# A change to a kernel

A Trainium2 kernel in Tile. Each change is traced through the code before it is run; then its result is given, and at the end why.

## The inputs

From the reference program:

~~~python
D_MODEL = 1024
BATCH = 1
SEQ = 256
DEPTH = 2
N_META = 16
HG_HEADS = 8
HG_DK = 128
HG_DV = D_MODEL // HG_HEADS
HG_DIM_K = HG_HEADS * HG_DK
HG_DIM_V = HG_HEADS * HG_DV
CHUNK = 16
PAD_FRONT = (-N_META) % CHUNK
CONV_DIM = D_MODEL
CONV_WIDTH = 31
D_FF = 2816
N_EXPERTS = 8
TOP_K = 2
D_FF_EXPERT = 3584
N_DENSE = (DEPTH + 1) // 2
N_MOE = DEPTH // 2
DN_ALPHA = (2 * DEPTH) ** 0.25
DN_BETA = (8 * DEPTH) ** -0.25
LN_EPS = 1e-5
RMS_EPS = 1e-6
OFF_Q = 0
OFF_F = OFF_Q + HG_DIM_K
OFF_I = OFF_F + HG_DIM_K
OFF_OG = OFF_I + HG_DIM_V
OFF_CV = OFF_OG + HG_DIM_V
OFF_CG = OFF_CV + CONV_DIM
OFF_GA = OFF_CG + CONV_DIM
OFF_GB = OFF_GA + D_MODEL
IN_COLS = OFF_GB + D_MODEL
kernel_name = "hgrn2_conformer_gated_moe_deepnorm"
~~~

The reference program's inputs, by name, type and shape:

~~~text
x: float32 [1, 256, 1024]
meta_tokens: float32 [16, 1024]
ln_in_g: float32 [1024]
ln_in_b: float32 [1024]
w_in: float32 [2, 1024, 8192]
lower_bounds: float32 [2, 1024]
hg_norm_g: float32 [2, 1024]
w_hg_out: float32 [2, 1024, 1024]
conv_w: float32 [2, 31, 1024]
conv_b: float32 [2, 1024]
conv_ln_g: float32 [2, 1024]
conv_ln_b: float32 [2, 1024]
w_conv_out: float32 [2, 1024, 1024]
w_out: float32 [2, 1024, 1024]
ln1_g: float32 [2, 1024]
ln1_b: float32 [2, 1024]
ffn_w_gate: float32 [1, 1024, 2816]
ffn_w_up: float32 [1, 1024, 2816]
ffn_w_down: float32 [1, 2816, 1024]
moe_router: float32 [1, 1024, 8]
moe_w_gate: float32 [1, 8, 1024, 3584]
moe_w_up: float32 [1, 8, 1024, 3584]
moe_w_down: float32 [1, 8, 3584, 1024]
ln2_g: float32 [2, 1024]
ln2_b: float32 [2, 1024]
~~~

## The kernel

This version passes the check below. Parts that the changes do not touch are left out, as marked.

~~~python
from contextlib import ExitStack
import concourse.bass as bass
import concourse.tile as tile
from concourse import mybir
from concourse.masks import make_identity
F32 = mybir.dt.float32
F32R = mybir.dt.float32r
I32 = mybir.dt.int32
U8 = mybir.dt.uint8
AF = mybir.ActivationFunctionType
ALU = mybir.AluOpType
AX = mybir.AxisListType
PSUM = bass.MemoryType.PSUM
P = 128
D = 1024
KB = D // P
NM = 16
S = 256
T = NM + S
NH = 8
TAPS = 31
PADL = TAPS - 1
FF = 2816
NE = 8
FFE = 3584
ALPHA = 4.0 ** 0.25
LN_EPS = 1e-5
# ... lines 28 to 33 stand in the diff
MID = 3
BP = (2, 3, 3, 4)
ORD = (0, 0), (0, 1), (1, 0)
FIRST = NE - 1
ORDER = [0, 2, 3, 4, 5, 6, 7]
WIDE = [0] * 21 + [1] * 21
G23, GSL, GW = (0, 4), (2, 3), (3, 1)
LATE = 3
CUT = 768
WARM = 22, 4, 11, 14, 13
VECS = ["lower_bounds", "hg_norm_g", "conv_b", "conv_ln_g", "conv_ln_b",
        "ln1_g", "ln1_b", "ln2_g", "ln2_b"]
def f32(ap):
    return ap.bitcast(F32)
class Halves:
    def __init__(self, tiles):
        self.t = tiles
    def blk(self, b, lo=0, hi=None):
        t = self.t[b // 4]
        return t[:, b % 4, lo:t.shape[2] if hi is None else hi]
# ... lines 54 to 65 left out
class Tables:
    LOG, SIG, SILU = "natural_log_exp_and_others", "sigmoid_and_others", "silu_and_others"
    SETS = {AF.Exp: (LOG,), AF.Ln: (LOG,), AF.Sigmoid: (SIG,), AF.Silu: (SILU,), AF.Tanh: (SILU, SIG)}
# ... lines 69 to 75 left out
    def activation(self, out, in_, func, **k):
        self.need(func)
        return self.eng.activation(out, in_, func, **k)
class Trunk:
    def __init__(self, ctx, tc, I, out):
        self.ctx, self.tc, self.nc, self.I, self.out = ctx, tc, tc.nc, I, out
# ... lines 82 to 85 left out
        self.hs = pool("halves", 17)
# ... lines 87 to 90 left out
        self.ps = pool("psum", 3, space=PSUM)
# ... lines 92 to 94 left out
        self.stream, self.fill, self.pend = [], [], []
        self.t_pe = self.t_dve = 0.0
        self.V = Priced(self.nc.vector, self)
        self.A = Tables(self.nc.scalar)
    def name(self, s="t"):
        self.n += 1
        return f"{s}{self.n}"
    def half(self, n, dt=F32, nm="hs", k=4):
        return self.hs.tile([P, k, n], dt, tag="hs", name=self.name(nm))
    def wide(self, n):
        return self.hs.tile([P, 4, n], F32, tag="wide", name=self.name("wide"), bufs=2)
    def halves(self, n, dt=F32, nm="hs"):
        return Halves([self.half(n, dt, nm), self.half(n, dt, nm)])
    def tmp(self, shape, dt=F32):
        return self.tp.tile(shape, dt, tag="tmp", name=self.name("tmp"))
    def mm(self, shape=(P, 512)):
        return self.ps.tile(list(shape), F32, tag="mm", name=self.name("mm"))
    def ca(self, shape=(P, 512)):
        return self.pc.tile(list(shape), F32, tag="ca", name=self.name("ca"))
    def st(self, shape=(P, 512)):
        return self.pst.tile(list(shape), F32, tag="st", name=self.name("st"))
    def warm(self, n):
        ps = self.ca((P, P))
        for _ in range(n):
# ... lines 119 to 121 left out
    def pump(self):
        for _ in range(1 if self.fill else 2):
            if self.stream:
                try:
                    next(self.stream[0])
                except StopIteration:
                    self.stream.pop(0)
        self.t_dve = max(self.t_dve, self.t_pe - 6.0)
        while self.fill and self.t_dve < self.t_pe - 2.0:
            try:
                next(self.fill[0])
            except StopIteration:
                self.fill.pop(0)
    def drain(self):
        while self.stream:
            try:
                next(self.stream[0])
            except StopIteration:
                self.stream.pop(0)
    def finish_fill(self):
        while self.fill:
            try:
                next(self.fill[0])
            except StopIteration:
                self.fill.pop(0)
    def flush(self):
        pend, self.pend = self.pend, []
        for f in pend:
            f()
    def split_half(self, hi, lo, src):
        self.A.activation(hi, src, AF.Copy, scale=0.5)
        self.V.scalar_tensor_tensor(lo, src, 0.5, f32(hi), op0=ALU.mult, op1=ALU.subtract)
    def split(self, hi, lo, src, eng=None):
        self.A.activation(hi, src, AF.Copy)
        (eng or self.V).tensor_tensor(lo, src, f32(hi), op=ALU.subtract)
    def plan(self):
        I = self.I
        u = []
        def piece(w, a, b, c0):
            u.append(w[a:b, c0:c0 + CW].rearrange("(k p) n -> p k n", p=P))
# ... lines 162 to 168 left out
        def layer(l):
            wi = I["w_in"][l]
            mat = {n: (wi, i * D) for i, n in enumerate(["Q", "F", "I", "OG", "CV", "CG", "GA", "GB"])}
            mat["CO"], mat["HO"], mat["WO"] = [(I[n][l], 0) for n in ("w_conv_out", "w_hg_out", "w_out")]
            at = lambda n, j: (mat[n][0], mat[n][1] + j * CW)
# ... lines 174 to 177 left out
            while order:
                if order[0] in (("CG", 0), ("CO", 0)):
                    both(at(*order.pop(0)), at(*order.pop(0)))
# ... lines 181 to 197 left out
    def load_ahead(self, upto):
        while len(self.loaded) < min(upto, len(self.units)):
            src = self.units[len(self.loaded)]
            src = src() if callable(src) else src
            if self.in_hs(len(self.loaded)):
                t = self.hs.tile([P, GR], F32, tag="hs", name=self.name("raw"))
# ... lines 204 to 220 left out
            hi = self.wp.tile([P, GR], F32R, tag="whi", name=self.name("whi"))
            lo = self.wp.tile([P, GR], F32R, tag="wlo", name=self.name("wlo"))
# ... lines 223 to 241 left out
    def take(self, n):
        i = self.used
        self.used += n
        self.prep(self.used)
        return [(hi[:, k, :], lo[:, k, :]) for hi, lo in self.ready[i:i + n] for k in range(hi.shape[1])]
    def gemm(self, x, lo, n, evac, psums=None, start=True, stop=True, kmap=None, kouter=False, before=None):
# ... lines 248 to 251 left out
        ps = psums or [self.mm((P, n)) for _ in range(2)]
        its = [(i, c) for i in range(k) for c in range(2)] if kouter else [(i, c) for c in range(2) for i in range(k)]
        for j, (i, c) in enumerate(its):
# ... lines 255 to 258 left out
            first, last = start and i == 0, stop and i == k - 1
# ... lines 260 to 271 left out
    def gemm_both(self, x, n, evacs, other, before=None):
        nc = self.nc
        ps = [[f((P, n)) for _ in range(2)] for f in (self.mm, other)]
        for i in range(KB):
# ... lines 276 to 280 left out
            for part, y in ORD:
                for u in range(2):
                    for c in range(2):
                        first, last = i == 0 and (part, y) == ORD[0], i == KB - 1 and (part, y) == ORD[2]
# ... lines 285 to 294 left out
    def consts(self):
        nc, cp, I = self.nc, self.cp, self.I
        self.ident = cp.tile([P, P], F32, name="ident")
# ... lines 298 to 306 left out
        nc.gpsimd.iota(a, pattern=[[1, P]], base=0, channel_multiplier=0)
        nc.gpsimd.iota(b, pattern=[[0, P]], base=0, channel_multiplier=1)
# ... lines 309 to 326 left out
    def params(self):
        nc, cp, I = self.nc, self.cp, self.I
        first = self.tmp([2 * KB, P])
        for i, nm in enumerate(("ln_in_g", "ln_in_b")):
            nc.scalar.dma_start(first[i * KB:(i + 1) * KB], I[nm].rearrange("(b p) -> b p", p=P))
        raw = self.hs.tile([P, 5, P], F32, tag="hs", name="params")
# ... lines 333 to 404 left out
        nc, I = self.nc, self.I
# ... lines 406 to 408 left out
            t = self.hs.tile([P, D], F32, tag="hs", name=self.name("xt"))
# ... lines 410 to 417 left out
        (last, _, k), (t0, _, _), (t1, _, _) = self.xt
# ... lines 419 to 425 left out
        self.A.activation(t0, t0, AF.Identity, scale=rs0, bias=nm)
# ... lines 427 to 430 left out
        pt = self.st()
# ... lines 432 to 451 left out
    def norm_sums(self, s, r, first, eng=None):
# ... lines 453 to 472 left out
        self.A.activation(v, v, AF.Ln, bias=self.eps[:, 0:1])
        self.A.activation(rs, v, AF.Exp, scale=-0.5)
# ... lines 475 to 481 left out
    def post_norm(self, r, s, g, b):
# ... lines 483 to 502 left out
        self.A.activation(v, v, AF.Ln, bias=self.eps[:, 0:1])
        self.A.activation(rs, v, AF.Exp, scale=-0.5)
        for i in range(1, ahead):
            shift(i)
        low = []
# ... lines 508 to 525 left out
        self.A.activation(r.blk(i), f32(h[0].blk(i)), AF.Copy, scale=ALPHA)
# ... lines 527 to 529 left out
        self.V.tensor_tensor(x, x, ps, op=ALU.add)
        if b < KB - 1:
            self.norm_sums(s, x, b == 0)
    def conv(self, l, u, ready, s, t0, n, out):
        nc = self.nc
        cw = self.cw[l]
        for j in range(4):
# ... lines 537 to 540 left out
            for tap in range(TAPS):
                for c in range(2):
                    b = 2 * j + c
                    src = u.blk(b, t0 + tap, t0 + tap + n)
# ... lines 545 to 555 left out
        for _ in range(2):
# ... lines 557 to 573 left out
    def forget(self, l, j, f, k):
        def evac(i, ps):
            ff, kk = f[:, (2 * j + i) % 4, :], k[:, (2 * j + i) % 4, :]
            self.A.activation(ff, ps, AF.Sigmoid)
            self.A.activation(kk, ps, AF.Sigmoid, scale=-1.0)
            if l:
                lb, om = self.lb[:, 2 * j + i:2 * j + i + 1], self.omlb[:, 2 * j + i:2 * j + i + 1]
                self.A.activation(ff, ff, AF.Identity, scale=om, bias=lb)
                self.A.activation(kk, kk, AF.Copy, scale=om)
        return evac
    def values(self, i, ps, j):
# ... lines 585 to 588 left out
        def turn():
            pt = self.ca()
            for b in range(2):
                nc.tensor.transpose(pt[:, b * P:(b + 1) * P], self.vals[i][:, b * P:(b + 1) * P], self.ident)
            self.A.activation(self.v[:, :, 2 * j + i, :], pt[:, :S].rearrange("p (b v) -> p b v", b=2), AF.Copy)
            if a == 3:
                self.pend.append(turn_tail)
# ... lines 596 to 600 left out
    def attention(self, hf, f, k, q):
# ... lines 602 to 604 left out
        banks = {}
# ... lines 606 to 609 left out
        def products(h, r=1):
            b = banks[h, r] = []
            p = self.ca()
            n = P - h if h >= 8 else P
            at = 0
            for w in (slice(0, P), slice(P, S)):
                d = p[:n, at:at + 2 * P].rearrange("p (a n) -> p a n", a=4)
                qw = runs(q, w, h, r)
                for i in range(4):
                    nc.tensor.matmul(d[:, i, :], k[:, i, w.start:w.start + n], qw[:, i], start=True, stop=True)
                at += 2 * P
                b.append(d)
                self.t_pe += 0.8
            if h <= 8:
                d = self.ca((P, 2 * NM))[:4 * NM]
                nc.tensor.matmul(d, kt.rearrange("p a t -> p (a t)"), runs(q, slice(S, T), h, r), start=True, stop=True)
                b.append(d.rearrange("p (a n) -> p a n", a=4))
                self.t_pe += 0.2
# ... lines 628 to 642 left out
        def join(h):
            def parts(x):
# ... lines 645 to 649 left out
            last = lambda x: x[:, :, h - 1:h] if h <= 8 else x[:, :, :, h - 1:h]
            (fl, fr), (kl, _), (_, qr) = parts(f), parts(k), parts(q)
            fl, fr = last(fl), last(fr)
# ... lines 653 to 675 left out
        hs = (1, 2, 4, 8, 16, 32, 64)
        even, odd = [lambda x, r=r: x.rearrange("p a (m r) -> p a m r", r=2)[:, :, :, r] for r in range(2)]
        def times(x, y):
            V.tensor_tensor(x, x, y, op=ALU.mult)
# ... lines 680 to 730 left out
    def mixer(self, l, h, before=None, residual=None):
# ... lines 732 to 742 left out
        sg = {}
# ... lines 744 to 827 left out
    def ffn(self, h):
# ... lines 829 to 832 left out
        hid = Halves(gh), Halves(gl)
# ... lines 834 to 867 left out
    def spread_rows(self, *names):
# ... lines 869 to 874 left out
        def part(r, dst):
# ... lines 876 to 881 left out
    def router_weights(self):
# ... lines 883 to 887 left out
        part = cp.tile([P, 2, NE], F32, name="rwp")
# ... lines 889 to 898 left out
        res += [self.hs.tile([P, D], F32, tag="wide", name=self.name("res"), bufs=2) for _ in range(2)]
# ... lines 900 to 908 left out
    def out_proj1(self, mx, res):
        nc = self.nc
        st = self.cp.tile([P, 2, 4, 6], F32, name="st1")
        lt = [self.st((P, NE)) for _ in range(2)]
        self.logit = self.cp.tile([P, 2, NE], F32, name="logit")
        def logits(j):
            pt = self.ca((P, 2, 2, P))
            for i in range(2):
                for tt in range(2):
                    k = 2 * j + i
                    nc.tensor.transpose(pt[:, i, tt, :], res[tt][:, k * P:(k + 1) * P], self.ident)
            t = self.tmp([P, 2, S])
            self.A.activation(t, pt.rearrange("p i t n -> p i (t n)"), AF.Copy)
            def f():
                for i in range(2):
                    k = 2 * j + i
                    for tt in range(2):
                        nc.tensor.matmul(lt[tt], t[:, i, tt * P:(tt + 1) * P], self.rw[:, 0, k, :], start=k == 0, stop=k == KB - 1)
            return f
        late = []
        for j in range(4):
            w = self.take(2)
            ps = [self.mm((P, CW)) for _ in range(2)]
            def products(k, tt):
                a = mx[0].blk(k, tt * P, (tt + 1) * P), mx[1].blk(k, tt * P, (tt + 1) * P)
                nc.tensor.matmul(ps[tt], a[0], w[k][0], start=k == 0, stop=False)
                nc.tensor.matmul(ps[tt], a[0], w[k][1], start=False, stop=False)
                nc.tensor.matmul(ps[tt], a[1], w[k][0], start=False, stop=k == KB - 1)
            if j == 0:
                for k in range(KB):
                    for tt in range(2):
                        products(k, tt)
            for tt in range(2):
                for k in range(KB if j else 0):
                    products(k, tt)
                v = res[tt][:, j * CW:(j + 1) * CW]
                nc.vector.tensor_tensor(v, ps[tt], v, op=ALU.add)
                nc.vector.bn_stats(st[:, tt, j, :], v)
                if tt == 0:
                    self.flush()
                    self.prep(self.used + SPLIT - 2)
                    if j:
                        late.append(logits(j - 1))
                elif late:
                    late.pop()()
# ... lines 954 to 957 left out
        for tt in range(2):
            nc.vector.bn_aggr(mv[:, tt], st[:, tt].rearrange("p c s -> p (c s)"))
        self.A.activation(rs, mv[:, :, 1], AF.Ln, bias=self.eps[:, 0:1])
        self.A.activation(rs, rs, AF.Exp, scale=-0.5)
# ... lines 962 to 965 left out
        w, z = slice(0, CUT), slice(CUT, D)
        def centre(tt, c):
            v.scalar_tensor_tensor(res[tt][:, c], res[tt][:, c], mv[:, tt, 0:1], g[:, c], op0=ALU.subtract, op1=ALU.mult)
        def scale(tt, c):
            v.scalar_tensor_tensor(res[tt][:, c], res[tt][:, c], rs[:, tt:tt + 1], b[:, c], op0=ALU.mult, op1=ALU.add)
# ... lines 971 to 973 left out
        centre(1, slice(0, D))
# ... lines 975 to 977 left out
        nc.gpsimd.tensor_tensor(res[0][:, w], res[0][:, w], b[:, w], op=ALU.add)
        for tt in range(2):
            lg = self.logit[:, tt]
            v.scalar_tensor_tensor(lg, lt[tt], rs[:, tt:tt + 1], self.rsum[:, 1], op0=ALU.mult, op1=ALU.add)
            v.scalar_tensor_tensor(lg, self.rsum[:, 0], nm[:, tt:tt + 1], lg, op0=ALU.mult, op1=ALU.add)
        self.affine = [lambda: scale(1, slice(0, D)), lambda: (centre(0, z), scale(0, z))]
        return res
    def moe_consts(self):
        nc, cp, I = self.nc, self.cp, self.I
        self.iota = cp.tile([P, 2 * P], F32, name="iota")
        nc.gpsimd.iota(self.iota, pattern=[[1, 2 * P]], base=0, channel_multiplier=0, allow_small_or_imprecise_dtypes=True)
        self.fold = cp.tile([P, SLIM], F32, name="fold")
        for i in range(2):
            nc.vector.tensor_copy(self.fold[i * SLIM:(i + 1) * SLIM], self.ident[i * SLIM:(i + 1) * SLIM, i * SLIM:(i + 1) * SLIM])
        self.count_all, self.count_before = [cp.tile([P, P], F32R, name=nm) for nm in ("count_all", "count_before")]
        t = self.tmp([P, P])
# ... lines 994 to 1002 left out
        self.rt = cp.tile([P, KB, NE], F32, name="rt")
        nc.gpsimd.dma_start(self.rt, I["moe_router"][0].rearrange("(k p) e -> p k e", p=P))
    def rank(self, out, x):
        v = self.nc.vector
        n = x.shape[1]
        sh = [P, n, NE, NE]
        gt, eq = self.tmp(sh), self.tmp(sh)
        xj, xe = x[:, :, None, :].to_broadcast(sh), x[:, :, :, None].to_broadcast(sh)
        v.tensor_tensor(eq, xj, xe, op=ALU.is_equal)
        v.tensor_tensor(gt, xj, xe, op=ALU.is_gt)
        v.tensor_tensor(eq, eq, self.tie[:, None].to_broadcast(sh), op=ALU.mult)
        v.tensor_tensor(gt, gt, eq, op=ALU.add)
        v.tensor_reduce(out, gt, axis=AX.X, op=ALU.add)
    def route(self):
        nc, cp = self.nc, self.cp
        v = nc.vector
        small = lambda nm, sh, dt=F32: cp.tile(sh, dt, name=nm)
# ... lines 1020 to 1022 left out
        nt, pp = self.st((P, 1, NE)), self.ca((P, 2, NE))
# ... lines 1024 to 1030 left out
        key, self.key = small("key", [P, 2, NE]), small("keyp", [P, 2, NE])
        v.scalar_tensor_tensor(key, pp, 1.0, f32(sel), op0=ALU.add, op1=ALU.mult)
        v.tensor_scalar(key, key, -1.0, None, op0=ALU.add)
        cnt = small("cnt", [P, 1, NE])
        at = small("at", [P, NE, NE])
        def sorted_by_count(out, x):
            n = x.shape[1]
            t = self.tmp([P, n, NE, NE])
            v.tensor_tensor(t, at[:, None].to_broadcast([P, n, NE, NE]), x[:, :, None, :].to_broadcast([P, n, NE, NE]),
                            op=ALU.mult)
            v.tensor_reduce(out, t, axis=AX.X, op=ALU.add)
        by, er = small("by", [P, 1, NE]), small("er", [P, 1, NE])
        ei, n = small("ei", [P, 2, NE]), small("ein", [P, 2, NE], I32)
        self.index, self.expert, self.count = n[:, 0], {}, n[:, 1]
        def ranks():
            v.tensor_copy(cnt, nt)
            v.tensor_copy(by, cnt)
            v.memset(by[:, :, FIRST:FIRST + 1], 2.0 * S)
            self.rank(er, by)
        def experts():
            v.tensor_tensor(at, er.to_broadcast([P, NE, NE]), self.iota[:, :NE, None].to_broadcast([P, NE, NE]), op=ALU.is_equal)
            sorted_by_count(ei[:, 0:1], self.iota[:, None, :NE])
            sorted_by_count(ei[:, 1:2], cnt)
            v.tensor_copy(n, ei)
        order = [ranks, experts, lambda: sorted_by_count(self.key, key), lambda: self.overflow(ei[:, 1])]
        exps, rest = self.gates(lg, f32(sel), sorted_by_count)
        self.exps, self.late = exps, [*order, rest]
# ... lines 1058 to 1069 stand in the diff
        mx, ex, sm = small("mx", [P, 2]), small("ex", [P, 2, NE]), small("sm", [P, 2])
        self.gate = small("gatep", [P, 2, NE])
        def exps():
            v.tensor_reduce(mx, lg, axis=AX.X, op=ALU.max)
            v.tensor_tensor(ex, lg, mx[:, :, None].to_broadcast([P, 2, NE]), op=ALU.subtract)
            self.A.activation(ex, ex, AF.Exp)
            self.A.need(AF.Silu)
        def rest():
            v.tensor_tensor(ex, ex, sel, op=ALU.mult)
            v.tensor_reduce(sm, ex, axis=AX.X, op=ALU.add)
            v.reciprocal(sm, sm)
            v.tensor_tensor(ex, ex, sm[:, :, None].to_broadcast([P, 2, NE]), op=ALU.mult)
            sorted_by_count(self.gate, ex)
# ... lines 1083 to 1090 left out
    def moe_units(self, seq):
        I = self.I
        def piece(kind, p, g, h):
            e = self.expert_of(p)
            e = bass.ds(e, 1) if p else slice(e, e + 1)
            if kind == "d":
                r = (4 * g + h) * P
                src = I["moe_w_down"][0, e, r:r + P, :]
            else:
                src = I["moe_w_gate" if kind == "g" else "moe_w_up"][0, e, 2 * h * P:(2 * h + 2) * P, g * 512:(g + 1) * 512]
            return src.rearrange("e (k p) n -> p (e k) n", p=P)
        return [lambda a=(kind, p, g, h): piece(*a) for kind, p, g in seq for h in range(4)]
    @staticmethod
    def moe_seq(positions, wide=(), last=None):
        extra = [(kind, 1, g) for g in range(G) for kind in "gud"]
        wide = list(wide)
        seq = []
        for p in positions:
            for g in range(G):
                seq += [("g", p, g), ("u", p, g)]
                if g and (p != last or g < G - LATE):
                    seq.append(("d", p, g - 1))
                for _ in range(wide.pop(0) if wide else 0):
                    seq.append(extra.pop(0))
            seq += [("d", p, g) for g in range(G - 1 if p != last else G - LATE - 1, G)]
        return seq
# ... lines 1117 to 1126 stand in the diff
        n = len(ps)
        per = D // (n * P)
        xs, box = {}, {"left": KB}
        def slice_(k):
            def f():
                if k % per == 0:
                    xs[k // per] = self.hs.tile([P, per, n, P], F32R, tag="hs", name=self.name("xg"))
                oh = box["oh"]
                pt = self.ca((P, n, 2, SLIM))
                for part in range(2):
                    for tt in range(2):
                        nc.tensor.matmul(pt[:, :, part, :], self.parts[part][tt][:, k * P:(k + 1) * P],
                                         oh[:, tt], start=tt == 0, stop=tt == 1)
                dst = xs[k // per][:, k % per].rearrange("p n (a s) -> p n a s", a=2)
                def evac():
                    box["left"] -= 1
                    if k % 2:
                        self.A.activation(dst, pt, AF.Copy)
                    else:
                        nc.vector.tensor_copy(dst, pt)
                self.pend.append(evac)
                if now:
                    self.flush()
            return f
        for i, p in enumerate(ps):
            self.x[p] = [lambda k, i=i: xs[k // per][:, k % per, i, :], box, i]
        todo = [lambda: box.update(oh=self.one_hot(ps, key, SLIM))] + [slice_(k) for k in range(KB)]
# ... lines 1154 to 1156 left out
        else:
            self.tasks += todo
    def gather(self, ps, key, width, now=False, first=None):
        nc = self.nc
        n = len(ps) * width
        per = D // width
        xs, box = {}, {"left": KB}
        def tiles():
            box["oh"] = self.one_hot(ps, key, width)
            for p in ps:
                for part in range(2):
                    for j in range(KB // per):
                        xs[p, part, j] = self.hs.tile([P, per, width], F32R, tag="hs", name=self.name("xg"))
            if first:
                first()
        def slice_(kk, part):
            def f():
                src, oh = self.parts[part], box["oh"]
                pt = self.ca((P, 2, len(ps), width))
                for i in range(2):
                    k = 2 * kk + i
                    for tt in range(2):
                        nc.tensor.matmul(pt[:, i], src[tt][:, k * P:(k + 1) * P], oh[:, tt], start=tt == 0, stop=tt == 1)
                def evac():
                    box["left"] -= 1
                    for i, p in enumerate(ps):
                        dst = xs[p, part, 2 * kk // per][:, 2 * kk % per:2 * kk % per + 2, :]
                        if part:
                            self.A.activation(dst, pt[:, :, i], AF.Copy)
                        else:
                            nc.vector.tensor_copy(dst, pt[:, :, i])
                self.pend.append(evac)
                if now:
                    self.flush()
            return f
        for i, p in enumerate(ps):
            self.x[p] = [[lambda k, part=part, p=p: xs[p, part, k // per][:, k % per, :] for part in range(2)], box, i]
        todo = [tiles] + [slice_(kk, part) for part in range(2) for kk in range(4)]
        if now:
            for f in todo:
# ... lines 1197 to 1268 stand in the diff
        for s, y in zip(self.sum, ys):
            for c in range(2):
                w = s[:, c * 512:(c + 1) * 512]
                if g == 0:
                    self.A.activation(w, y[c], AF.Copy)
                else:
                    self.nc.vector.tensor_tensor(w, w, y[c], op=ALU.add)
# ... lines 1276 to 1316 stand in the diff
            return
        s = self.sg[p]
        def turn():
            pt = self.ca((P, 2, 4, SLIM))
            for j, x in enumerate((s, t)):
                for i in range(4):
# ... lines 1323 to 1329 stand in the diff
                self.hid[p, g] = fs
            self.pend.append(act)
        self.pend2.append(turn)
    def turned(self, oh, i, m, keep=False):
        x = f32(oh[:, :, i])
        box = []
        if oh.shape[3] == SLIM:
            t = self.tmp([P, 2, 2, SLIM])
            self.nc.vector.tensor_copy(t, x[:, :, None, :].to_broadcast([P, 2, 2, SLIM]))
            x = t.rearrange("p t a s -> p t (a s)")
        def turn():
            box.append(self.four(F32R)[:, :m * 2 * P].rearrange("p (m t s) -> p m t s", m=m, t=2) if keep else
                       self.tmp([P, m, 2, P], F32R))
            pt = self.ca((P, m, 2, P))
            for j in range(m):
                for tt in range(2):
                    self.nc.tensor.transpose(pt[:, j, tt, :], x[:, tt, j * P:(j + 1) * P], self.ident)
            self.pend.append(lambda: self.A.activation(box[0], pt, AF.Copy))
        return box, turn
    def turn_ahead(self, p):
        _, box, i = self.x[p]
        self.ot[p], turn = self.turned(box["oh"], i, 1, True)
        self.tasks.append(turn)
    def finish(self, p):
        nc = self.nc
        ys = self.y.pop(p)
        _, box, i = self.x[p]
        oh = box["oh"]
        width = oh.shape[3]
        parts = []
        for y in ys:
            yh, yl = [self.hs.tile([P, D], F32R, tag="hs", name=self.name("ys")) if self.y_hs or len(ys) == 2 else self.four(F32R)
                      for _ in range(2)]
            for c in range(2):
                w = slice(c * 512, (c + 1) * 512)
                self.split(yh[:, w], yl[:, w], y[c])
            parts.append((yh, yl))
        m = len(ys)
        if p in self.ot:
            ot, todo = self.ot.pop(p), []
        else:
            ot, turn = self.turned(oh, i, m)
            todo = [turn]
        def back(tt, c):
            def f():
                w = slice(c * 512, (c + 1) * 512)
                z = self.ca((P, 512))
                k = 0
                for j in range(m):
                    for part in parts[j]:
                        nc.tensor.matmul(z, ot[0][:, j, tt, :], part[:, w], start=k == 0, stop=k == 2 * m - 1)
                        k += 1
                a = self.acc[tt][:, w]
                self.pend.append(lambda: nc.vector.scalar_tensor_tensor(a, z, self.gate[:, tt, p:p + 1], a,
                                                                        op0=ALU.mult, op1=ALU.add))
            return f
        work = todo + [back(tt, c) for tt in range(2) for c in range(2)]
        self.tasks = self.tasks + work if p == 1 else work + self.tasks
    def second(self):
        late, self.pend2 = self.pend2, []
# ... lines 1390 to 1395 stand in the diff
            while self.x[p][1]["left"]:
                if self.pend:
                    self.flush()
                else:
                    self.tasks.pop(0)()
            self.moe_item(kind, p, g, p in wide, p in slim)
            self.second()
            for i in range(4 if n < ahead else 1):
                if self.tasks:
                    if i:
                        self.flush()
                    self.tasks.pop(0)()
                    if n < ahead:
                        self.flush()
        while self.pend or self.pend2 or self.tasks:
            self.flush()
            self.second()
            if self.tasks:
                self.tasks.pop(0)()
    def moe(self, ht):
        nc = self.nc
        self.x, self.y, self.hid, self.sg, self.tasks, self.pend2, self.acc = {}, {}, {}, {}, [], [], ht
        late = []
        self.prep(self.used + SPLIT, late)
        key = self.route()
        slim = range(4, NE)
        seq = self.moe_seq(ORDER, WIDE, ORDER[-1])
        hh, hl = [[self.hs.tile([P, D], F32R, tag="hs", name=self.name("hp")) for _ in range(2)] for _ in range(2)]
        self.A.activation(hh[1], ht[1], AF.Copy)
        w, z = slice(0, CUT), slice(CUT, D)
        def rest():
            self.A.activation(hh[0][:, w], ht[0][:, w], AF.Copy)
            self.affine[1]()
            self.A.activation(hh[0][:, z], ht[0][:, z], AF.Copy)
            low = lambda eng, tt, c: eng.tensor_tensor(hl[tt][:, c], ht[tt][:, c], f32(hh[tt][:, c]), op=ALU.subtract)
            low(nc.vector, 1, slice(0, D))
            low(nc.gpsimd, 0, w)
            low(nc.vector, 0, z)
            self.exps()
            for f in late:
                f()
        self.parts = hh, hl
        self.gather([0], key, CAP, True, rest)
        self.tasks += [lambda tt=tt: self.A.activation(ht[tt], ht[tt], AF.Copy, scale=ALPHA) for tt in range(2)]
        self.ot, self.y_hs = {}, False
        self.units += self.moe_units(seq[21:])
# ... lines 1442 to 1448 stand in the diff
        self.last_stats(ht)
    def moe_rest(self, ht):
        nc = self.nc
        self.sum, self.sg, self.x, self.y = None, {}, {}, {}
# ... lines 1453 to 1459 stand in the diff
                        self.y_hs = p > 2
                        n = nc.values_load(self.count[0:1, p:p + 1], min_val=0, max_val=S)
# ... lines 1462 to 1468 stand in the diff
                            self.gather_slim([p], key2, now=True)
                            self.moe_run(seq, {}, slim=[p])
            self.A.need(AF.Ln)
            self.last_stats(ht)
        with self.tc.manual_schedule():
            self.last_norm(ht)
    def last_stats(self, r):
        for tt in range(2):
            for c in range(2):
                self.nc.vector.bn_stats(self.stats[:, tt, c], r[tt][:, c * 512:(c + 1) * 512])
    def last_norm(self, r):
        nc, V = self.nc, self.nc.vector
        mv, rs, nm = self.moments
        g, b = self.gb["ln2_g"], self.gb["ln2_b"]
        for tt in range(2):
            V.bn_aggr(mv[:, tt], self.stats[:, tt, 0:2].rearrange("p c s -> p (c s)"))
        self.A.activation(rs, mv[:, :, 1], AF.Ln, bias=self.eps[:, 0:1])
        self.A.activation(rs, rs, AF.Exp, scale=-0.5)
        w, z = slice(0, CUT), slice(CUT, D)
        for tt in range(2):
# ... lines 1489 to 1494 left out
            nc.gpsimd.tensor_tensor(r[tt][:, z], r[tt][:, z], b[:, z], op=ALU.add)
            V.scalar_tensor_tensor(r[tt][:, w], r[tt][:, w], rs[:, tt:tt + 1], b[:, w], op0=ALU.mult, op1=ALU.add)
            nc.sync.dma_start(out[:, w], r[tt][:, w])
            nc.sync.dma_start(out[:, z], r[tt][:, z])
    def setup(self):
        for _ in range(3):
# ... lines 1501 to 1506 left out
        for _ in range(4):
            yield
        total()
    def run(self):
# ... lines 1511 to 1519 left out
        with self.tc.manual_schedule():
# ... lines 1521 to 1533 left out
            def before(i):
                if i + 2 <= KB:
                    block(i + 2)
            self.stream.append(self.setup())
# ... lines 1538 to 1544 left out
        self.mp = self.ctx.enter_context(self.tc.tile_pool(name="moe", bufs=2))
# ... lines 1546 to 1556 left out
def kernel(**inputs):
# ... lines 1558 to 1562 left out
    for name in _INS:
        a = np.ascontiguousarray(inputs[name])
        arrays[f"in_{name}_dram"] = a
        aps[name] = nc.dram_tensor(f"in_{name}_dram", a.shape, mybir.dt.from_np(a.dtype), kind="ExternalInput").ap()
    out = nc.dram_tensor("out_0_dram", (1, S, D), F32, kind="ExternalOutput").ap()
# ... lines 1568 to 1571 left out
~~~

## The check

Each version is built for the chip and then run in the instruction-level simulator with its race detector on. The run must end, and the outputs must be finite and agree with the reference within bounds. A version can fail by a data race, a semaphore race, a deadlock, NaN or inf, wrong values, a read of memory that it has not written, or a refusal by the build. The simulator fills memory that was never written with NaN and refuses most reads of bytes that still belong to an earlier tile. Tile gives a tile its slot at its first write; tiles of one tag take their slots in the order in which the code first writes them, while other ready work may be reordered; a deadlock over slots is found when the kernel is built. The race detector takes semaphore waits and drains, with what follows from them, as order. Queue order serves between TensorE's matmuls and transposes, except in the row-tile case below; on another engine it does not order a compute instruction's write after an earlier compute instruction's read, whatever the distance. It also counts as data races, when nothing orders them, two engines on one PSUM bank and 32-partition quadrant, reads included; two matmuls from different row tiles of one tiling mode into one bank and quadrant; and two Pool instructions in which different Q7 cores both read or both write the same 16 partitions, the cores being counted from each operand's start partition. A wait on an engine's compute instruction covers its earlier compute instructions. Most reads of SBUF or PSUM bytes last written under another tensor's name are refused, padding included.

## Change 1, to the kernel above

~~~diff
--- before.py
+++ after.py
@@ -28,6 +28,7 @@
 RMS_EPS = 1e-6
 G = FFE // 512
 CW, CAP, SLIM, GR = 256, 128, 64, 1024
+FULL, SECOND = CAP + SLIM, "second"
 RAW, SPLIT, DENSE = 6, 6, 244
 AHEAD, EXTRA, END = DENSE + 6, 6, 340
 PIECES = DENSE + 8 * 12 * G
@@ -1058,12 +1059,12 @@
         return key[:, :, FIRST:FIRST + 1]
     def overflow(self, count):
         v = self.nc.vector
-        t = self.tmp([P, 3])
+        t = self.tmp([P, 4])
         self.over = self.cp.tile([P, 1], I32, name="over")
-        for j, (p, cap) in enumerate(((0, CAP), (2, CAP), (4, SLIM))):
+        for j, (p, cap) in enumerate(((0, CAP), (1, FULL), (2, CAP), (4, SLIM))):
             v.tensor_scalar(t[:, j:j + 1], count[:, p:p + 1], -float(cap), 0.0, op0=ALU.add, op1=ALU.max)
-        v.tensor_tensor(t[:, 0:1], t[:, 0:1], t[:, 1:2], op=ALU.add)
-        v.tensor_tensor(self.over, t[:, 0:1], t[:, 2:3], op=ALU.add)
+        v.tensor_tensor(t[:, 0:2], t[:, 0:2], t[:, 2:4], op=ALU.add)
+        v.tensor_tensor(self.over, t[:, 0:1], t[:, 1:2], op=ALU.add)
     def gates(self, lg, sel, sorted_by_count):
         nc, v = self.nc, self.nc.vector
         small = lambda nm, sh: self.cp.tile(sh, F32, name=nm)
@@ -1117,10 +1118,12 @@
     def one_hot(self, ps, key, width):
         n = len(ps)
         oh = self.mp.tile([P, 2, n, width], F32R, tag="oh", name=self.name("oh"), bufs=3)
-        sh = [P, n, width]
+        parts = [(0, FULL, 0), (FULL, width, CAP)] if width > CAP else [(0, width, 0)]
         for tt in range(2):
-            self.nc.vector.tensor_tensor(oh[:, tt], self.iota[:, None, :width].to_broadcast(sh),
-                                         key[:, tt, ps[0]:ps[-1] + 1, None].to_broadcast(sh), op=ALU.is_equal)
+            for a, b, c in parts:
+                sh = [P, n, b - a]
+                self.nc.vector.tensor_tensor(oh[:, tt, :, a:b], self.iota[:, None, c:c + b - a].to_broadcast(sh),
+                                             key[:, tt, ps[0]:ps[-1] + 1, None].to_broadcast(sh), op=ALU.is_equal)
         return oh
     def gather_slim(self, ps, key, now=False):
         nc = self.nc
@@ -1197,72 +1200,94 @@
                 f()
         else:
             self.tasks += todo
+    def gather_lanes(self, p, key):
+        nc = self.nc
+        xs, box = {}, {"left": KB}
+        def tiles():
+            box["oh"] = self.one_hot([p], key, 2 * CAP)
+            for part in (0, 1, SECOND):
+                xs[part] = self.hs.tile([P, KB, P], F32R, tag="hs", name=self.name("xg"))
+        def slice_(kk, part):
+            def f():
+                src, oh = self.parts[part], box["oh"]
+                pt = self.ca((P, 2, 2 * CAP))
+                for i in range(2):
+                    k = 2 * kk + i
+                    for tt in range(2):
+                        nc.tensor.matmul(pt[:, i], src[tt][:, k * P:(k + 1) * P], oh[:, tt, 0], start=tt == 0, stop=tt == 1)
+                def evac():
+                    box["left"] -= 1
+                    b = slice(2 * kk, 2 * kk + 2)
+                    a = slice(part * SLIM, (part + 1) * SLIM)
+                    for dst, v in ((xs[part][:, b], pt[:, :, :CAP]), (xs[SECOND][:, b, a], pt[:, :, CAP:FULL])):
+                        if part:
+                            self.A.activation(dst, v, AF.Copy)
+                        else:
+                            nc.vector.tensor_copy(dst, v)
+                self.pend.append(evac)
+            return f
+        self.x[p] = [[lambda k, part=part: xs[part][:, k, :] for part in range(2)], box, 0]
+        self.x[SECOND] = [lambda k: xs[SECOND][:, k, :], box, 0]
+        self.tasks += [tiles] + [slice_(kk, part) for part in range(2) for kk in range(4)]
     def moe_item(self, kind, p, g, wide, slim):
         nc = self.nc
+        lanes = [(p, False), (SECOND, True)] if wide else [(p, slim)]
         if kind == "d" and wide:
             self.y[p] = [[self.ca((P, 512)) for _ in range(2)], [self.mm((P, 512)) for _ in range(2)]]
         elif kind == "d" and g == 0:
             self.y[p] = [[self.st((P, 512)) for _ in range(2)]]
-        while kind == "d" and (p, g) not in self.hid:
+        while kind == "d" and any((q, g) not in self.hid for q, _ in lanes):
             self.flush()
             self.second()
         if kind != "d":
-            x = self.x[p][0]
-            banks = [self.mm((P, 512)) for _ in range(2 if wide else 1)]
-        if kind == "d":
-            f = self.hid.pop((p, g))
+            banks = [self.mm((P, 512)) for _ in lanes]
+        else:
+            hid = [self.hid.pop((q, g)) for q, _ in lanes]
         near = kind == "d" and p != NE - 1 and g == G - 2 and not wide
         for h in range(4):
-            w = self.take(1)
+            (whi, wlo), *more = self.take(1)
             if kind == "d":
-                whi, wlo = w[0]
-                for j, y in enumerate(self.y[p]):
-                    for c in range(2):
-                        cc = slice(c * 512, (c + 1) * 512)
-                        if slim:
-                            nc.tensor.matmul(y[c], f[:, h], whi[:, cc], start=h + g == 0, stop=False)
-                            nc.tensor.matmul(y[c], f[:, h], wlo[:, cc], start=False, stop=h == 3 and g == G - 1)
-                            continue
-                        a, b = [x[:, h, j * P:(j + 1) * P] for x in f]
-                        first, last = h == 0 and (wide or g == 0), h == 3 and (wide or g == G - 1)
-                        nc.tensor.matmul(y[c], a, whi[:, cc], start=first, stop=False)
-                        nc.tensor.matmul(y[c], a, wlo[:, cc], start=False, stop=False)
-                        nc.tensor.matmul(y[c], b, whi[:, cc], start=False, stop=last)
+                first, last = h == 0 and (wide or g == 0), h == 3 and (wide or g == G - 1)
+                for c in range(2):
+                    cc = slice(c * 512, (c + 1) * 512)
+                    high, low = [], []
+                    for (_, thin), y, f in zip(lanes, self.y[p], hid):
+                        high += [(y[c], f[:, h])] if thin else [(y[c], f[0][:, h]), (y[c], f[1][:, h])]
+                        low += [(y[c], f[:, h] if thin else f[0][:, h])]
+                    self.products(high, low, whi[:, cc], wlo[:, cc], first, last)
             else:
-                for j in range(4 if wide else 1):
-                    for i, (whi, wlo) in enumerate(w):
-                        first, last = h == 0 and i == 0, h == 3 and i == 1
-                        if slim:
-                            nc.tensor.matmul(banks[0], x(2 * h + i), whi, start=first, stop=False)
-                            nc.tensor.matmul(banks[0], x(2 * h + i), wlo, start=False, stop=last)
-                            continue
-                        a, b = x[0](2 * h + i), x[1](2 * h + i)
-                        if wide:
-                            dst = banks[j // 2][:, (j % 2) * CW:(j % 2 + 1) * CW]
-                            cc = slice(j * P, (j + 1) * P)
-                            first = first and j % 2 == 0
-                            nc.tensor.matmul(dst, whi[:, cc], a, start=first, stop=False, skip_group_check=True)
-                            nc.tensor.matmul(dst, whi[:, cc], b, start=False, stop=False, skip_group_check=True)
-                            nc.tensor.matmul(dst, wlo[:, cc], a, start=False, stop=last, skip_group_check=True)
-                        else:
-                            nc.tensor.matmul(banks[0], a, whi, start=first, stop=False)
-                            nc.tensor.matmul(banks[0], b, whi, start=False, stop=False)
-                            nc.tensor.matmul(banks[0], a, wlo, start=False, stop=last)
+                for i, (whi, wlo) in enumerate([(whi, wlo), *more]):
+                    high, low = [], []
+                    for (q, thin), d in zip(lanes, banks):
+                        x, k = self.x[q][0], 2 * h + i
+                        high += [(d, x(k))] if thin else [(d, x[0](k)), (d, x[1](k))]
+                        low += [(d, x(k) if thin else x[0](k))]
+                    self.products(high, low, whi, wlo, h == 0 and i == 0, h == 3 and i == 1)
             if h in ((0, 2) if near else (1,)):
                 self.flush()
             if near and h == 1:
                 self.second()
             self.prep(self.used + SPLIT - 1)
-        if slim and kind != "d":
-            self.pend.append(lambda: self.fold_parts(kind, p, g, banks[0]))
-        elif kind == "g":
-            self.pend.append(lambda: self.silu(p, g, banks))
-        elif kind == "u":
-            self.pend.append(lambda: self.times(p, g, banks, wide))
-        elif wide:
-            self.pend.append(lambda: self.gain(p, g, self.y[p]))
-        elif g == G - 1:
-            self.pend.append(lambda: self.finish(p))
+        if kind == "d":
+            if wide:
+                self.pend.append(lambda: self.gain(p, g, self.y[p]))
+            elif g == G - 1:
+                self.pend.append(lambda: self.finish(p))
+            return
+        for (q, thin), d in zip(lanes, banks):
+            if thin:
+                self.pend.append(lambda q=q, d=d: self.fold_parts(kind, q, g, d))
+            elif kind == "g":
+                self.pend.append(lambda q=q, d=d: self.silu(q, g, d))
+            else:
+                self.pend.append(lambda q=q, d=d: self.times(q, g, d))
+    def products(self, high, low, whi, wlo, first, last):
+        seen = []
+        for d, x in high:
+            self.nc.tensor.matmul(d, x, whi, start=first and not any(d is e for e in seen), stop=False)
+            seen.append(d)
+        for d, x in low:
+            self.nc.tensor.matmul(d, x, wlo, start=False, stop=last)
     def gain(self, p, g, ys):
         if g == 0:
             self.sum = [self.four(F32) for _ in ys]
@@ -1276,41 +1301,37 @@
         if g == G - 1:
             self.y[p] = [[s[:, c * 512:(c + 1) * 512] for c in range(2)] for s in self.sum]
             self.finish(p)
-    def silu(self, p, g, banks):
-        t = self.four(F32) if len(banks) == 2 else self.tmp([P, 512])
-        for i, b in enumerate(banks):
-            self.A.activation(t[:, i * 512:(i + 1) * 512], b, AF.Silu)
+    def silu(self, p, g, bank):
+        t = self.lane_tmp(p)
+        self.A.activation(t, bank, AF.Silu)
         self.sg[p] = t
+    def lane_tmp(self, p):
+        if p == SECOND:
+            return self.shared[:, 512:]
+        if not (p == 1 and self.lanes):
+            return self.tmp([P, 512])
+        self.shared = self.four(F32)
+        return self.shared[:, :512]
     def four(self, dt):
         return self.mp.tile([P, D], dt, tag="four", name=self.name("four"), bufs=6)
-    def times(self, p, g, banks, wide):
-        nc = self.nc
-        if wide:
-            f = self.four(F32)
-            for i, b in enumerate(banks):
-                nc.vector.tensor_tensor(f[:, i * 512:(i + 1) * 512], self.sg[p][:, i * 512:(i + 1) * 512], b, op=ALU.mult)
-            fh, fl = [self.hs.tile([P, 4, CW], F32R, tag="hs", name=self.name("fw")) for _ in range(2)]
+    def times(self, p, g, bank):
+        nc = self.nc
+        f = self.lane_tmp(p)
+        nc.vector.tensor_tensor(f, self.sg[p], bank, op=ALU.mult)
+        fs = self.hs.tile([P, 2, 4, P], F32R, tag="hs", name=self.name("fs"))
+        fh, fl = fs[:, 0], fs[:, 1]
+        def turn():
+            pt = self.ca((P, 4, P))
+            for i in range(4):
+                nc.tensor.transpose(pt[:, i, :], f[:, i * P:(i + 1) * P], self.ident)
             def split():
-                self.split(fh, fl, f.rearrange("p (b n) -> p b n", b=4))
+                self.split(fh, fl, pt)
                 self.hid[p, g] = fh, fl
-            self.pend2.append(split)
-        else:
-            f = self.tmp([P, 512])
-            nc.vector.tensor_tensor(f, self.sg[p], banks[0], op=ALU.mult)
-            fs = self.hs.tile([P, 2, 4, P], F32R, tag="hs", name=self.name("fs"))
-            fh, fl = fs[:, 0], fs[:, 1]
-            def turn():
-                pt = self.ca((P, 4, P))
-                for i in range(4):
-                    nc.tensor.transpose(pt[:, i, :], f[:, i * P:(i + 1) * P], self.ident)
-                def split():
-                    self.split(fh, fl, pt)
-                    self.hid[p, g] = fh, fl
-                self.pend.append(split)
-            self.pend2.append(turn)
+            self.pend.append(split)
+        self.pend2.append(turn)
     def fold_parts(self, kind, p, g, bank):
         nc = self.nc
-        t = self.tmp([P, 512])
+        t = self.lane_tmp(p)
         self.A.activation(t, bank, AF.Copy)
         if kind == "g":
             self.sg[p] = t
@@ -1323,7 +1344,7 @@
                     nc.tensor.matmul(pt[:, j, i, :], x[:, i * P:(i + 1) * P], self.fold, start=True, stop=True)
             def act():
                 a, f = self.tmp([P, 4, SLIM]), self.tmp([P, 4, SLIM])
-                fs = self.tmp([P, 4, P], F32R)
+                fs = self.hs.tile([P, 4, P], F32R, tag="hs", name=self.name("fs")) if p == SECOND else self.tmp([P, 4, P], F32R)
                 self.A.activation(a, pt[:, 0], AF.Silu)
                 nc.vector.tensor_tensor(f, a, pt[:, 1], op=ALU.mult)
                 self.split(fs[:, :, :SLIM], fs[:, :, SLIM:], f)
@@ -1390,6 +1411,7 @@
         for f in late:
             f()
     def moe_run(self, seq, start, ahead=0, wide=(), slim=()):
+        self.lanes = bool(wide)
         for n, (kind, p, g) in enumerate(seq):
             if kind == "g" and (p, g) in start:
                 start[p, g]()
@@ -1442,7 +1464,7 @@
         self.tasks += self.late
         self.moe_run(seq, {G23: lambda: self.gather([2, 3], self.key, CAP),
                            GSL: lambda: self.gather_slim(slim, self.key),
-                           GW: lambda: self.gather([1], self.key, 2 * CAP),
+                           GW: lambda: self.gather_lanes(1, self.key),
                            (7, 1): lambda: self.spread_rows("ln2_g", "ln2_b"),
                            (7, 4): lambda: self.turn_ahead(7)}, 2, [1], slim)
         self.A.need(AF.Ln)
@@ -1453,7 +1475,7 @@
         over = nc.values_load(self.over[0:1, 0:1], min_val=0, max_val=S)
         with self.tc.If(over > 0):
             key2 = self.cp.tile([P, 2, NE], F32, name="key2")
-            for ps, cap in (((0,), CAP), ((2, 3), CAP), ((4, 5, 6, 7), SLIM)):
+            for ps, cap in (((0,), CAP), ((1,), FULL), ((2, 3), CAP), ((4, 5, 6, 7), SLIM)):
                 nc.vector.tensor_scalar(key2, self.key, -float(cap), None, op0=ALU.add)
                 with ExitStack() as inner:
                     for p in ps:
@@ -1462,7 +1484,7 @@
                         inner.enter_context(self.tc.If(n > cap))
                         seq = self.moe_seq([p])
                         self.units += self.moe_units(seq)
-                        if cap == CAP:
+                        if cap >= CAP:
                             self.gather([p], key2, CAP, now=True)
                             self.moe_run(seq, {})
                         else:
~~~

### Trace

1. The hunks, in order.
- Constants: `FULL` = 128 + 64 = 192, `SECOND` a dictionary key.
- `overflow`: `t` becomes [P, 4] and gains the term (1, FULL).
- `one_hot`: for width 256, columns 0:192 compare with iota 0:192, columns 192:256 with iota 128:192.
- `gather_lanes`: three "hs" tiles [P, 8, 128] F32R, and `ca` tiles (P, 2, 256).
- `moe_item`/`products`: a wide item runs two lanes (position 1 and SECOND), two `mm` banks for g/u, and `ca` plus `mm` pairs for d.
- `silu`, `times`, `fold_parts`, `lane_tmp`: the wide temporaries are halves of a "four" tile (bufs 6); the `fs` of SECOND moves to "hs".
- `moe_run` sets `self.lanes`; GW calls `gather_lanes`.
- `moe_rest`: adds group ((1,), FULL), and `cap >= CAP` selects `gather`.

2. `overflow`. All four columns are written by the loop, then `t[:, 0:2] += t[:, 2:4]` and `over = t0 + t1`. The in-place operand matches the output exactly and the second input is disjoint. With 512 assignments, the sum is bounded by 128 + 64 + 128 + 64 = 384 taken term by term. Jointly, counts of 256 and 256 at positions 0 and 1 give 128 + 64 = 192; position 2 overflowing needs position 1 at least as large, which leaves less for the rest. `max_val=S` holds.

3. `one_hot`. `self.iota` is [P, 256], so slices 0:192 and 128:192 are in range. All 256 columns are written for both `tt`. Column s < 192 is slot s; column 192 + s is slot 128 + s again. For width ≤ CAP, `parts` is the old single write.

4. `gather_lanes`. `pt` is 512 fp32, one bank. Group i = 0 closes (`stop=tt == 1`) before `start` of i = 1 in the same bank. The Trainium skill, "PSUM — Partial Sum Buffer", states that a first matmul clears bits and not data, so the i = 0 result stays. Each `evac` reads `pt` from one engine only: Vector for part 0, Scalar for part 1. `xs[part][:, b]` takes slots 0..127, shape [P, 2, 128]. `xs[SECOND][:, b, a]` takes slots 128..191, hi into columns 0:64 and lo into 64:128. Four `kk` by two parts cover every byte and bring `left` from 8 to 0. Whether the wait on `left` is a loop over position 1 rests on line 1395 and its unprinted `if`; `self.x[1]` carries the same `box`. The old gather of width 256 took 2 × 2 "hs" tiles of 4 KiB; this takes three.

5. g and u matmuls. `take(1)` yields two (hi, lo) pairs of 512 columns, k = 2h + i runs 0..7. `high` is (bank0, xhi), (bank0, xlo), (bank1, xs); `seen` gives `start` to the first and third only at h = 0, i = 0. `low` holds one entry per bank, so each bank gets one `stop` at h = 3, i = 1. The groups interleave, but in different banks. For a lone slim lane the order is hi then lo, as before. Bank1 rows 0:64 hold hi·W and rows 64:128 hold lo·W, which `self.fold` sums.

6. d matmuls. `more` is empty, since a down piece has 128 rows. `zip(lanes, self.y[p], hid)` pairs lane 1 with the `ca` pair and SECOND with the `mm` pair. `first` for a slim lane, `h == 0 and g == 0`, equals the old `h + g == 0`. For wide, each g starts and stops its own group, and `gain` adds them. The thin `f[:, h]` has hi in 0:64 and lo in 64:128, so `ys[1]` row s and row 64 + s are the two parts of slot 128 + s.

7. `finish(1)`. m = 2, width 256, so `turned` skips the SLIM copy. j = 1 transposes columns 128:256: slots 128..191 twice, by step 3. The matmul over those 128 rows adds both parts back into each token. This matches step 6.

8. Does `lane_tmp(SECOND)` get the right `self.shared`? `pend` receives lane 1 first, then SECOND, and `flush` runs them in order. For g: `silu` makes tile A and writes A[:, :512]; `fold_parts` writes A[:, 512:]. For u: `times` makes B, reading A[:, :512]; `fold_parts` writes B[:, 512:] and captures `s` = A[:, 512:] and `t`. Both halves are written under one name before their turns read them. In `moe_rest`, `moe_run(seq, {})` sets `lanes` False, so position 1 uses `tmp`.

9. Schedule of wide items. WIDE is 21 zeros, then 21 ones; ORDER gives 7 × 7 groups. The extras fall one per group at positions 4, 5, 6: g(1,0), u(1,0), d(1,0), g(1,1) and so on to d(1,6). Between extras stand slim g, u, d items, each with a flush at h = 1 (or at 0 and 2) and a `second()`. After u(1,g): the next item flushes `times` and `fold_parts`, `second()` runs both turns, the item after flushes `split` and `act`. Both `hid` entries exist before d(1,g), which is four items on.

10. PSUM slots. "mm" has 3: a wide g takes two while one earlier slim bank can be live, and that bank's reader is flushed at h = 1; the old code took two banks too. New is the order bank0/bank1 at h = 0, both first written before the flush. At most the preceding item d holds none, so two of three suffice. After a wide g, the next slim g takes the third slot and flushes both readers before the slim u allocates. The "ca" depth is on a left-out line. `second()` now takes two `ca` tiles in one call after a wide u, where the old code took none; their readers are flushed inside the next item, which is a slim u or g using only `mm`. A task in between adds a third tile unflushed. `turned` and `back` beside a turn already held two, and a third depends on the unseen depth.

11. SBUF slots. "four": `self.sum` holds 2, A and B hold 2, and a slim `finish` takes 2, giving 6 at worst. The old code also had `t` and `f` as two "four" tiles, though B now lives until the turns, one `second()` as before. `ot` for position 7 comes after the extras end. "hs": two tiles per wide group as before (`fh`, `fl` against two `fs`), with one fewer from the gather. `act` for SECOND takes two `tmp` tiles; the depth is not printed.

12. `moe_rest`. The new level nests `tc.If(n > 192)` with key2 = key − 192 and a gather of width 128; at most 64 tokens remain, so they fit. `self.y_hs = p > 2` is False, and `finish` uses "four". `p == 1` only appends its work last, and the final loop drains it. A further branch adds registers and weight units, whose limits are not printed.

13. Weighing. No printed line gives an unwritten read or a wrong slot mapping. The riskiest new access is the transposed columns 128:256 of `oh` against `ys[1]`, closed by `(FULL, width, CAP)`. A slot deadlock on "ca" or "tmp" stays possible on unseen depths. The forecast is a pass.

Verdict before the run: it passes the check (chance of passing: 70 in 100).

### Result

The version deadlocked.

~~~text
DeadlockException: Deadlock detected!
Tile four4385_21223 (needed by I-20043, BassTileConditionalBlock from kernel.py::1476) is waiting for a slot of tag 'four' of pool 'moe' (bufs=6); only 2 of that tag's slots are held (by four3794_19069, four3795_19071), but this control-flow block can't start until as many are free as its body uses.
If the tiles on a line above must be live at the same time, raise bufs= for their tag or give some of them another tag.
  line 1590, in kernel: with tile.TileContext(nc) as tc:
~~~

## Trying a fix

The message holds back I-20043, the block `with self.tc.If(over > 0):`, for four4385, a tile of its body. Tag four has bufs=6; four3794 and four3795 hold two, leaving 4. The holders are likely the rows of `spread_rows("ln2_g", "ln2_b")`, which `last_norm` reads after the block. In the body only `finish` takes "four" tiles, `yh` and `yl`, while `y_hs` is False: before the change positions 0 and 2, 2 + 2 = 4; the new group `((1,), FULL)` makes 6. The count that fits the refusal is thus the sum over the sibling branches. `self.y_hs = p > 2` leaves position 1 on "four". A repair can return the body to four such tiles; "hs" already serves position 3, which has the same gather and items.

~~~diff
--- before.py
+++ after.py
@@ -1480,5 +1480,5 @@
                 with ExitStack() as inner:
                     for p in ps:
-                        self.y_hs = p > 2
+                        self.y_hs = p not in (0, 2)
                         n = nc.values_load(self.count[0:1, p:p + 1], min_val=0, max_val=S)
                         inner.enter_context(self.tc.If(n > cap))
~~~

Position 1 now puts `yh` and `yl` in "hs", so the body takes 2 + 2 "four" tiles beside the two held: 6 of 6, as before the change. Both tags' tiles are [P, D] F32R here, so the values do not move. The new risk is "hs" with its 17 slots, yet position 3 already runs the same load inside one more nested block. Other tags and the wide path stay unproven, since the build stopped first; a pass is likelier. Chance of passing: 77 in 100.

The patched version passed the check.

The run confirms that moving the pair of position 1 to "hs" lets the version build and pass (not run on a chip). It cures the shortage and gives up no part of the change. It does not show who holds the two slots: naming `spread_rows` guesses at left-out lines. Nor does the sum over branches hold for every tag: positions 0 and 1 alone now allocate at least 20 "hs" tiles against 17 slots.

## Why change 1 failed

The deciding rule stands in the message, here for a tag of which the body uses no more tiles than bufs and holds none of them beforehand: a control-flow block starts only when as many slots of the tag are free as its body uses. Until the change, `self.y_hs = p > 2` protected these lines: it left only positions 0 and 2 on "four" and sent the later ones to "hs". The new group adds position 1, for which the flag is False, so its pair also goes to "four": six tiles in the body, with four slots free.

On a chip. The build stops while the instructions are being ordered, so no program exists and nothing reaches a chip.

The trace in hindsight. Step 12 stood on the fault and left it: "`self.y_hs = p > 2` is False, and `finish` uses "four"." It assumed that the tag had room and counted nothing. The line was itself the sign that the passing kernel rationed this tag inside the block; the patched version changes that line alone.

Step 11 counted "four" ("giving 6 at worst") only for the main `moe_run`, not for the body of the `If`. It was right on "one fewer from the gather": the old gather took four tiles of [P, 4, 256], the new one takes three. Step 13 placed the deadlock risk on "ca" or "tmp" and omitted "four".

Step 10 took the item before a wide one to be a d. At g = 0 of a position `moe_seq` puts the extra directly after a slim u, whose bank is still live, so all three "mm" slots are in use there. Step 4 called the `if` before the wait on `left` unprinted. The diff prints it, `if kind == "g" and (p, g) in start:`, and by its indentation the wait stands outside it, so it runs for every item. Neither slip caused the failure.

To carry over. When a change adds tiles to the body of a `tc.If`, as a new branch does, or holds more tiles across it, count per tag what each branch allocates before and after, and compare it with bufs minus the tiles held outside, since, where the body uses no more tiles of a tag than bufs and holds none of them beforehand, the block starts only when as many slots are free as its body uses. A sum over the branches that newly exceeds the free slots is a warning, though not a rule for every tag. A flag that diverts tiles to another tag, such as `y_hs`, must be evaluated for the new case.
